# A change to a kernel

A Trainium2 kernel in raw Bass. Each change is traced through the code before it is run; then its result is given, and at the end why.

## The inputs

From the reference program:

~~~python
D_MODEL = 1024
BATCH = 1
SEQ = 256
DEPTH = 2
CHUNK = 64
N_A_LAYERS = DEPTH // 2
N_B_LAYERS = DEPTH - N_A_LAYERS
GMLP_BLOCK = 128
GMLP_WIDTH = D_MODEL
GMLP_GROUPS = 8
GMLP_GROUP_DIM = GMLP_WIDTH // GMLP_GROUPS
N_HEADS = 16
HEAD_DIM = D_MODEL // N_HEADS
LEFT_CHUNKS = 8
BAND = (LEFT_CHUNKS + 1) * CHUNK
PAD = LEFT_CHUNKS * CHUNK
REL_CLIP = 128
REL_SIZE = 2 * REL_CLIP + 1
D_FF = ((8 * D_MODEL // 3 + 127) // 128) * 128
CONV_WIDTH = 3
EPS = 1e-6
NEG_INF = -1e30
PLE_DIM = 256
SB_HEADS = 8
SB_HEAD_DIM = 64
SB_WIDTH = SB_HEADS * SB_HEAD_DIM
RW_HEADS = 8
RW_HEAD_DIM = 64
RW_WIDTH = RW_HEADS * RW_HEAD_DIM
RW_DECAY_LORA = 64
RW_AAA_LORA = 64
RW_GATE_LORA = 160
RW_GN_EPS = 64e-5
RW_IN = 3 * RW_WIDTH + RW_DECAY_LORA + RW_AAA_LORA + RW_GATE_LORA
HYB_IN = 3 * SB_WIDTH + RW_IN
HYB_OUT = SB_WIDTH + RW_WIDTH
MLA_HEADS = 16
MLA_NOPE = 64
MLA_ROPE = 32
MLA_V = 64
MLA_Q_RANK = 384
MLA_KV_RANK = 256
MLA_DOWN = MLA_Q_RANK + MLA_KV_RANK + MLA_ROPE
def setup_inputs(seed=0):
    out = dict(first_inputs(seed))
    for name, value in second_inputs(seed + 1).items():
        if name != "x":
            out[name + "_2"] = value
    return out
def setup_inputs(seed=0):
    import zlib
    import numpy as np
    out = dict(_drawn_inputs(seed))
    spreads = {}
    factors = {'a_v_norm_g': 5.007,
     'a_b_s': 7.592,
     'kv_norm_g': 8.0,
     'b_norm_g': 8.0,
     'f_conv_b': 5.26,
     'ffn_conv_b_2': 8.0,
     'ple_gate_norm_2': 5.866,
     'rw_a0_2': 4.227,
     'rw_k_k_2': 2.999,
     'rw_ln_w_2': 3.168,
     'rw_ln_b_2': 8.0,
     'mla_q_norm_2': 8.0,
     'mla_kv_norm_2': 5.198}
    for name, (base, spread) in spreads.items():
        noise = np.random.default_rng([zlib.crc32(name.encode()), seed]).standard_normal(out[name].shape)
        drawn = base * np.exp(spread * noise) if base else spread * noise
        out[name] = __import__('jax').numpy.asarray(drawn.astype(out[name].dtype))
    for name, factor in factors.items():
        out[name] = (out[name] * factor).astype(out[name].dtype)
    return out
~~~

## The kernel

This version passes the check below. Parts that the changes do not touch are left out, as marked.

~~~python
from contextlib import ExitStack
import numpy as np
import concourse.bass as bass
from concourse import mybir
F32 = mybir.dt.float32
F32R = mybir.dt.float32r
I32 = mybir.dt.int32
ALU = mybir.AluOpType
ACT = mybir.ActivationFunctionType
AX_X = mybir.AxisListType.X
P = 128
T = 256
D = 1024
KD = D // P
FF = 2816
KF = FF // P
PAIRS = KF // 2
CHUNK = 16 * P
RING = 4
AHEAD = 3
EPS = 1e-6
GN_EPS = 64e-5
NEG = -1e30
HCON = 6 * 128 + 6 * 64
HEADS = 16
RBLK = 4
RCH = 64
NRCH = T // RCH
MLA_SCALE = 96 ** -0.5
DECAY = -float(np.exp(np.float64(-0.5)))
_PLAN = [("gm_u", 2), ("gm_v", 4), ("gm_w", 2), ("gm_o", 4), ("up0", 22), ("dn0", 11),
         ("at_k", 4), ("at_q", 4), ("at_v", 4), ("at_o", 4), ("up1", 22), ("dn1", 11),
         ("hy", 14), ("hy_o", 4), ("up2", 22), ("dn2", 11), ("pl_p0", 1), ("pl_g0", 4),
         ("ml_d", 3), ("ml_k", 2), ("ml_v", 1), ("ml_q", 3), ("ml_o", 4),
         ("up3", 22), ("dn3", 11), ("pl_p1", 1), ("pl_g1", 4)]
C0, NCH = {}, 0
for _name, _n in _PLAN:
    C0[_name] = NCH
    NCH += _n
_VECS = [("a_norm", 8), ("a_vnorm", 8), ("kv_norm", 8), ("b_norm", 8), ("f_norm0", 8), ("f_norm1", 8),
         ("cw0", 132), ("cw1", 132), ("cb0", 44), ("cb1", 44), ("fin1", 8),
         ("at_norm0", 8), ("at_norm1", 8), ("ff_norm0", 8), ("ff_norm1", 8),
         ("cw2", 66), ("cw3", 66), ("cb2", 22), ("cb3", 22),
         ("pl_norm0", 8), ("pl_norm1", 8), ("pl_gnorm0", 8), ("pl_gnorm1", 8),
         ("rw_mu", 15), ("rw_a0", 4), ("rw_kk", 4), ("rw_ka", 4), ("rw_rk", 4), ("rw_lnw", 4), ("rw_lnb", 4),
         ("q_norm", 3), ("c_norm", 2), ("fin2", 8),
         ("eps", 1), ("gn_eps", 1), ("freq", 1), ("turn", 1), ("phase", 1), ("ln256", 1)]
VC, NV = {}, 0
# ... lines 49 to 65 stand in the diff
BESIDE = 8
def source(c):
    if c < 2:
        return c + 4
    if c < 6:
        return c - 2
    if C0["at_q"] <= c < C0["at_q"] + 4:
        return c + 4
    if C0["at_v"] <= c < C0["at_v"] + 4:
        return c - 4
    if c in (C0["hy"] + 9, C0["hy"] + 10):
        return 2 * C0["hy"] + 19 - c
    if C0["ml_d"] <= c < C0["ml_d"] + 3:
        return C0["ml_d"] + (c - C0["ml_d"] + 1) % 3
    if C0["ml_k"] <= c < C0["ml_q"]:
        return c + 3
    if C0["ml_q"] <= c < C0["ml_o"]:
        return c - 3
    return c
LOOPED = ((2, C0["at_q"] // RING), ((C0["at_o"] + RING - 1) // RING, (C0["hy"] + 9) // RING),
          ((C0["hy"] + 10) // RING + 1, C0["ml_d"] // RING),
          ((C0["ml_o"] + RING - 1) // RING, NCH // RING), (NCH, NCH))
BY_ACT = (0, 1, 2, 8, 9, 11, 13, 12, 14, 15, 16, 17, 19, 20, 21)
BY_DVE = (3, 4, 5, 6, 7, 8, 10, 14, 16, 18)
EVACS = {4: 2}
MADE_AT = {12: 13, 13: 12, 10: 11, 11: 10}
def build(nc, stream, x_t, vecs, wst, bsp, rel, hyc, w0, lora, mlc, pos, p_t, out):
    with ExitStack() as ctx:
        def sem(name):
            return ctx.enter_context(nc.semaphore(name))
        def sb(name, shape, dt=F32, where=ctx):
            return where.enter_context(nc.sbuf_tensor(name, shape, dt))
        raw = [sb(f"raw{i}", [P, CHUNK]) for i in range(RING)]
        w_hi = [sb(f"w_hi{i}", [P, CHUNK], F32R) for i in range(RING)]
        sb("lo_offset", [P, 32])
        w_lo = [sb(f"w_lo{i}", [P, CHUNK], F32R) for i in range(RING)]
        hT = sb("hT", [P, KD, T])
        vec = sb("vec", [P, NV])
        eye_ones = sb("eye_ones", [P, 2 * P])
        rs = sb("rs", [P, T])
# ... lines 106 to 110 left out
        with ExitStack() as ph:
            xt = sb("xt", [P, KD, T], where=ph)
            xA = sb("xA", [P, KD, 2, T], F32R, ph)
# ... lines 114 to 153 left out
            stats, heads_out = (at_st, ml_st), (xA, xB)
# ... lines 155 to 180 left out
        ps = ctx.enter_context(nc.psum_tensor("ps", [P, 8, 512], F32))
        eye, ones = eye_ones[:, 0:P], eye_ones[:, P:2 * P]
        def half(bank, h):
            return ps[:, bank, T * h:T * h + T]
# ... lines 185 to 201 left out
        chunk_used = sem("chunk_used")
# ... lines 203 to 205 left out
        h_updated = sem("h_updated")
        sq_made = sem("sq_made")
        ss_summed = sem("ss_summed")
        sq_added = sem("sq_added")
        sq_folded = sem("sq_folded")
        rs_made = sem("rs_made")
        gate_half, tail_sq = sem("gate_half"), sem("tail_sq")
# ... lines 213 to 217 left out
        raw_hi = sem("raw_hi")
        raw_lo = sem("raw_lo")
        raw_scaled = sem("raw_scaled")
        dve_own = sem("dve_own")
        act_own = sem("act_own")
# ... lines 223 to 276 left out
        def early_tile(n):
            return xB if n in (N_FF1, N_HY, N_ML) else xA
# ... lines 279 to 289 left out
        class Chunk:
            def __init__(self, first, it=None):
                self.first, self.it, self.slot = first, it, first % RING
            def count(self, more):
                return self.first + more if self.it is None else self.it * RING + (self.first + more)
            def landed(self):
                n = 16 * (self.first // RING + 1)
                return n if self.it is None else self.it * 16 + n
            def ahead(self):
                if self.it is None and self.first + AHEAD >= NCH:
                    return None
                return Chunk(self.first + AHEAD, self.it)
# ... lines 302 to 306 left out
        def wait_up(eng, g):
            if g in ends_chunk:
                eng.wait_ge(chunk_used, ends_chunk[g] + 1)
# ... lines 310 to 312 left out
        def _(sp):
# ... lines 314 to 341 left out
            for b in range(4):
                sp.wait_ge(xt_made, FINAL_XT + b + 1)
# ... lines 344 to 346 left out
        def _(pool):
# ... lines 348 to 361 left out
            pool.wait_ge(h_updated, 8)
# ... lines 363 to 377 left out
            pool.wait_ge(h_updated, 16)
            pool.dma_start(hcon[:], hyc[:, 2 * P:]).then_inc(hy_landed, 16)
            pool.dma_start(w0b, bass.AP(w0.tensor, 0, [[0, P], [1, 512]])).then_inc(hy_landed, 16)
            pool.wait_ge(x_lo_made, 5 * (OUT_HY + 1))
            pool.dma_start(lora_w[:], lora).then_inc(lora_landed, 16)
            add_squares(N_FF2)
            pool.wait_ge(h_updated, 20)
# ... lines 385 to 388 left out
            add_squares(N_PL0)
            add_squares(N_ML)
            add_squares(N_FF3)
            pool.wait_ge(h_updated, 32)
            pool.dma_start(pl_in[:], p_t[1]).then_inc(p_landed, 16)
            add_squares(N_PL1)
            add_squares(N_FIN2)
        @block.scalar
        def _(act):
            own = Own(act, act_own)
            def split_hi(c):
# ... lines 400 to 402 left out
                at_least(act, chunk_used, c.count(1 - RING))
# ... lines 404 to 413 left out
            def square(n, b, preload=True):
                if b == 0 and preload:
                    nc.scalar.preload_act_table_set("natural_log_exp_and_others")
                act.wait_ge(h_updated, 4 * (n - 1) + b + 1)
# ... lines 418 to 425 left out
            def root_norm(n):
                act.wait_ge(ss_summed, n + 1)
                inverse_root(rs[:], half(4, 0), D, rs_made)
# ... lines 429 to 432 left out
            def round_x(o, dst):
                for u in range(len(UNITS)):
                    round_unit(o, dst, u)
# ... lines 436 to 443 left out
            def ffn(f, n):
# ... lines 445 to 460 left out
                def pair(q, par, cu, cg, first=False, second=False):
# ... lines 462 to 467 left out
                    if both:
                        act.wait_ge(chunk_used, cu.count(1))
                        if first:
                            act.wait_ge(raw_scaled, SCALED_AT[n] + 1)
# ... lines 472 to 479 left out
                    act.wait_ge(chunk_used, cg.count(1))
                    if first:
                        act.wait_ge(raw_scaled, SCALED_AT[n] + 2)
# ... lines 483 to 508 left out
            def exponent(a, m):
                act.wait_ge(max_made, KD * a + m + 1)
                pr, st = probs[a][m % 3], stats[a]
                for i in range(2):
                    for t, (lo, hi) in enumerate(((0, P), (P, 384))):
# ... lines 514 to 558 left out
            def gelu(g):
                act.wait_ge(chunk_used, g + 1)
# ... lines 561 to 565 left out
                else:
                    act.wait_ge(raw_scaled, g + 1 if g < 2 else g - 3)
# ... lines 568 to 582 left out
            for u in range(4):
                round_unit(OUT_GATED, xB, u)
            gelu(7)
            round_unit(OUT_GATED, xB, 4)
            split_and_square("gm_o", N_FF0)
            round_x(OUT_FF0, xB)
# ... lines 589 to 593 left out
            round_x(OUT_KV, xB)
            early = EARLY[N_AT][1]
            for g in range(1, early):
                split_hi(Chunk(C0["at_k"] + g).ahead())
            def qkv_copy(g):
                act.wait_ge(chunk_used, C0["at_k"] + g + 1)
# ... lines 600 to 607 left out
            for g in range(5):
                if g >= early:
                    split_hi(Chunk(C0["at_k"] + g).ahead())
                else:
                    act.wait_ge(raw_scaled, SCALED_AT[N_AT] + g + 1)
                qkv_copy(g)
                if g == early - 1:
                    round_x(OUT_Q, xA)
# ... lines 616 to 655 left out
            round_x(OUT_FF1, xA)
# ... lines 657 to 667 left out
            inverse_root(rs[:], rs[:], 1, rs_made)
            split_hi(Chunk(c0 + 1).ahead())
            round_x(OUT_HY, xA)
# ... lines 671 to 690 left out
            def hy_copy(g):
                act.wait_ge(chunk_used, c0 + g + 1)
                if g < EARLY[N_HY][1]:
                    act.wait_ge(raw_scaled, SCALED_AT[N_HY] + g + 1)
# ... lines 695 to 783 left out
                           (20, 7), (21, 1)):
                copy_product(i, dst)
            for b in range(2):
                act.wait_ge(g_proj, b + 1)
                nc.scalar.activation(slot[4][:, 2 * b:2 * b + 2, :],
                                     ps[:, 3, :].rearrange("p (b t) -> p b t", b=2), ACT.Copy).then_inc(g_out, 1)
            act.wait_ge(ch_y, 1)
            for b in range(2):
                nc.scalar.activation(slot[12][:, 2 * b:2 * b + 2, :],
                                     ps[:, 4 + b, :].rearrange("p (b t) -> p b t", b=2), ACT.Copy).then_inc(y_made, 1)
            for b in range(2):
                act.wait_ge(yc_made, b + 1)
                nc.scalar.activation(slot[13][:, 2 * b:2 * b + 2, :], slot[12][:, 2 * b:2 * b + 2, :],
                                     ACT.Square).then_inc(y_sq, 1)
            for b in range(2):
                act.wait_ge(y_var, b + 1)
                own.mark(nc.scalar.activation(slot[14][:, 2 * b:2 * b + 2, :],
                                              ps[:, b, :].rearrange("p (b t) -> p b t", b=2), ACT.Ln,
                                              bias=col("gn_eps")))
                own.wait()
                nc.scalar.activation(slot[14][:, 2 * b:2 * b + 2, :], slot[14][:, 2 * b:2 * b + 2, :], ACT.Exp,
                                     scale=-0.5).then_inc(y_rstd, 1)
            for b in range(2):
                act.wait_ge(ro_made, b + 1)
                nc.scalar.activation(xB[:, 4 + 2 * b:6 + 2 * b, 0, :], slot[15][:, 2 * b:2 * b + 2, :],
                                     ACT.Copy).then_inc(ro_hi, 1)
            co = C0["hy_o"]
            nc.scalar.preload_act_table_set("natural_log_exp_and_others")
            split_hi(Chunk(co + 1).ahead())
            square(N_FF2, 0, preload=False)
            split_hi(Chunk(co + 2).ahead())
            for b in range(1, 4):
                square(N_FF2, b)
            split_hi(Chunk(co + 3).ahead())
            split_hi(Chunk(co + 4).ahead())
            root_norm(N_FF2)
# ... lines 820 to 829 stand in the diff
                    else:
                        act.wait_ge(chunk_used, c0 + 1)
                    nc.scalar.activation(pl_sq[:, 2 * b:2 * b + 2, :], ps[:, b, :].rearrange("p (b t) -> p b t", b=2),
                                         ACT.Square).then_inc(e_evac, 1)
                split_hi(Chunk(c0).ahead())
                act.wait_ge(e_ss, i + 1)
                inverse_root(pl_rb[:], half(5, 1), D, e_rs)
                for g in range(4):
                    c = Chunk(c0 + 1 + g)
                    if g < 3:
# ... lines 840 to 852 stand in the diff
                                         ACT.Sigmoid).then_inc(g_on, 1)
                    if g == 3:
                        nc.scalar.preload_act_table_set("natural_log_exp_and_others")
                    for b in ((), (0,), (1,), (2, 3))[g]:
                        square(n + 1, b, preload=False)
                split_hi(c.ahead())
                root_norm(n + 1)
            ple(0)
            c0 = C0["ml_d"]
            def split_nope_hi(c):
                act.wait_ge(raw_landed[c.slot], c.landed())
                act.wait_ge(chunk_used, c.count(1 - RING))
                nc.scalar.activation(packed(w_hi[c.slot]), nope(raw[c.slot]), ACT.Copy).then_inc(hi_made, 1)
            def latent(s):
                act.wait_ge(raw_scaled, SCALED_AT[N_ML] + s + 1)
                b, n = ((2, 2), (4, 1), (0, 2))[s]
                two = ps[:, s, 0:n * T].rearrange("p (b t) -> p b t", b=n)
                nc.scalar.activation(xt[:, b:b + n, :], two, ACT.Square).then_inc(c_evac, 1)
                for k, h in ((((2, 0),), (), ((0, 0), (1, 1)))[s]):
                    nc.scalar.activation(xA[:, k, 0, :], half(s, h), ACT.Copy, scale=col("q_norm", k)).then_inc(lq_hi, 1)
                if s < 2:
                    nc.scalar.activation(xA[:, 3 + s, 0, :], half(s, 1 - s), ACT.Copy,
                                         scale=col("c_norm", s)).then_inc(kv_hi, 1)
            def latent_roots():
                act.wait_ge(c_ss, 2)
                own.mark(nc.scalar.activation(ml_tok[:, 0:2], ps[:, 4, 0:2], ACT.Ln, bias=col("eps"), scale=1.0 / 384))
                own.mark(nc.scalar.activation(ml_tok[:, 2:4], ps[:, 4, 2:4], ACT.Copy))
                own.wait()
                nc.scalar.activation(ml_tok[:, 0:2], ml_tok[:, 0:2], ACT.Exp, scale=-0.5).then_inc(c_rs, 1)
            def v_copy(i):
                wait_up(act, 8 + i)
                t, n = divmod(i, 2)
                nc.scalar.activation(ml_v[:, t, 512 * n:512 * n + 512], ps[:, V_BANK[i], :], ACT.Copy,
                                     scale=ml_tok[:, 2 + t:3 + t]).then_inc(ml_evac, 1)
            def q_copy(m):
                wait_up(act, 12 + m)
# ... lines 889 to 945 left out
            split_and_square("ml_o", N_FF3)
            round_x(OUT_FF3, xB)
            ffn(3, N_FF3)
            ple(1)
        @block.vector
        def _(dve):
# ... lines 952 to 955 left out
            def split_lo(c):
                if c is None:
                    return
                dve.wait_ge(hi_made, c.count(1))
                nc.vector.tensor_tensor(w_lo[c.slot][:], raw[c.slot][:], w_hi[c.slot][:].bitcast(F32),
                                        ALU.subtract).then_inc(lo_made, 1)
            def root(n):
                dve.wait_ge(rs_made, n + 1)
# ... lines 964 to 995 left out
            def scale_x(o, dst, gain):
                for k in range(KD):
                    nc.vector.scalar_tensor_tensor(out=xt[:, k, :], in0=hT[:, k, :],
                                                   scalar=col(gain, k), in1=rs[:],
                                                   op0=ALU.mult, op1=ALU.mult).then_inc(xt_made, 1)
                    if k in rest_after:
                        rest_x(o, dst, rest_after[k])
                rest_x(o, dst, 4)
# ... lines 1004 to 1011 left out
            def scale_early(n, i, c, bank):
                dve.wait_ge(chunk_used, c + 1)
                two = ps[:, bank, :].rearrange("p (b t) -> p b t", b=2)
                nc.vector.tensor_tensor(two, two, rs[:].unsqueeze(1).broadcast_to([P, 2, T]),
                                        ALU.mult).then_inc(raw_scaled, 1)
            def add_quarter(b, bank):
                nc.vector.tensor_tensor(hT[:, 2 * b:2 * b + 2, :], hT[:, 2 * b:2 * b + 2, :],
                                        ps[:, bank, :].rearrange("p (b t) -> p b t", b=2),
                                        ALU.add).then_inc(h_updated, 1)
            def add_projection(name, n, banks=(4, 5, 6, 7)):
                for g in range(4):
                    split_lo(Chunk(C0[name] + g).ahead())
                    dve.wait_ge(chunk_used, C0[name] + g + 1)
# ... lines 1025 to 1030 left out
            def ffn(f, n):
# ... lines 1032 to 1049 left out
                def product(q, par):
# ... lines 1051 to 1054 left out
                    else:
                        up = ps[:, 2 * par, :].rearrange("p (b t) -> p b t", b=2)
                        if isinstance(q, int) and q == 0:
                            dve.wait_ge(raw_scaled, SCALED_AT[n] + 1)
# ... lines 1059 to 1065 left out
                def pair(q, par, cu, cg, first=False, second=False):
                    product_first = second and f == 2
                    if first:
                        for i in range(2):
                            scale_early(n, i, c0 + i, i)
# ... lines 1071 to 1107 left out
                for b in range(4):
                    if b < 3:
                        dve.wait_ge(down_bank, 3 * f + b + 1)
                    else:
                        dve.wait_ge(chunk_used, d0 + PAIRS)
# ... lines 1113 to 1127 left out
            def biased_max(a, m, bias, sign, by=None):
# ... lines 1129 to 1132 left out
                for i in range(2):
                    for t, (lo, hi) in enumerate(((0, P), (P, 384))):
# ... lines 1135 to 1144 left out
            def normalise(a, m):
# ... lines 1146 to 1148 left out
                for i in range(2):
                    for t, (lo, hi) in enumerate(((0, P), (P, 384))):
# ... lines 1151 to 1179 left out
            root(N_GM)
            for g in range(2):
                scale_early(N_GM, g, g, g)
# ... lines 1183 to 1199 left out
            scale_early(N_GM, 2, 6, 2)
            for k in range(KD):
                if k == 6:
                    scale_early(N_GM, 3, 7, 3)
# ... lines 1204 to 1216 left out
                if k in rest_after:
                    rest_x(OUT_GATED, xB, rest_after[k])
            rest_x(OUT_GATED, xB, 4)
            split_lo(Chunk(7).ahead())
            add_projection("gm_o", N_FF0)
            root(N_FF0)
            scale_x(OUT_FF0, xB, "f_norm0")
            ffn(0, N_FF0)
            root(N_AT)
            refine(rs[:], half(4, 0), D, at_pr[0][:, 0, 0:T])
            scale_x(OUT_KV, xB, "kv_norm")
            early = EARLY[N_AT][1]
            def at_max(m):
                biased_max(0, m, lambda i, t: at_bias[:, 2 * m + i, P * (1 - t):T], -1.0)
            scale_early(N_AT, 0, C0["at_k"], 0)
            scale_early(N_AT, 1, C0["at_k"] + 1, 1)
            split_lo(Chunk(C0["at_k"] + 1).ahead())
            scale_early(N_AT, 2, C0["at_k"] + 2, 2)
            dve.wait_ge(x_lo_made, 5 * OUT_Q)
            scale_x(OUT_Q, xA, "b_norm")
# ... lines 1237 to 1272 left out
            root(N_FF1)
            scale_x(OUT_FF1, xA, "f_norm1")
# ... lines 1275 to 1278 left out
            link(nc.vector.scalar_tensor_tensor(out=rs[:], in0=half(4, 1), scalar=1.0 / D, in1=fin_rs[:], op0=ALU.mult,
                                                op1=ALU.mult))
            nc.vector.tensor_tensor(rs[:], rs[:], fin_rs[:], ALU.mult).then_inc(fin_mean, 1)
            split_lo(Chunk(c0).ahead())
            nc.vector.tensor_scalar(om_mu[:], col("rw_mu", 0, 15), -1.0, 1.0, ALU.mult, ALU.add).then_inc(mu_ready, 1)
            root(N_HY)
            link(nc.vector.tensor_tensor(rs[:], rs[:], fin_rs[:], ALU.mult))
            scale_x(OUT_HY, xA, "at_norm0")
# ... lines 1287 to 1318 left out
            for g in range(3):
                scale_early(N_HY, g, c0 + g, g)
# ... lines 1321 to 1454 left out
            for b in range(2):
                dve.wait_ge(y_mean, b + 1)
                y = slot[12][:, 2 * b:2 * b + 2, :]
                nc.vector.tensor_tensor(y, y, ps[:, b, :].rearrange("p (b t) -> p b t", b=2), ALU.subtract).then_inc(yc_made, 1)
            dve.wait_ge(yc_made, 2)
            for k in range(RBLK):
                own.mark(nc.vector.scalar_tensor_tensor(out=slot[15][:, k, :], in0=slot[12][:, k, :],
                                                        scalar=col("rw_lnw", k), in1=slot[4][:, k, :], op0=ALU.mult,
                                                        op1=ALU.mult))
            dve.wait_ge(bonus_made, 6)
            for b in range(2):
                own.wait()
                dve.wait_ge(y_rstd, b + 1)
                y = slot[15][:, 2 * b:2 * b + 2, :]
                link(nc.vector.tensor_tensor(y, y, slot[14][:, 2 * b:2 * b + 2, :], ALU.mult))
                nc.vector.tensor_tensor(y, y, slot[9][:, 2 * b:2 * b + 2, :], ALU.add).then_inc(ro_made, 1)
            for b in range(2):
                dve.wait_ge(ro_hi, b + 1)
                nc.vector.tensor_tensor(xB[:, 4 + 2 * b:6 + 2 * b, 1, :], slot[15][:, 2 * b:2 * b + 2, :],
                                        xB[:, 4 + 2 * b:6 + 2 * b, 0, :].bitcast(F32), ALU.subtract).then_inc(ro_lo, 1)
            co = C0["hy_o"]
            for g in range(4):
                if g == 1 or g == 2:
                    split_lo(Chunk(co + g).ahead())
                dve.wait_ge(chunk_used, co + g + 1)
                if g == 0:
                    dve.wait_ge(fin_scaled, KD)
                add_quarter(g, 4 + g)
                if g:
                    rest_early(N_FF2, g - 1)
            rest_early(N_FF2, 3)
            fold_squares(N_FF2)
            split_lo(Chunk(co + 3).ahead())
            split_lo(Chunk(co + 4).ahead())
            root(N_FF2)
            scale_x(OUT_FF2, xB, "ff_norm0")
# ... lines 1491 to 1508 stand in the diff
                        own.wait()
                    added = nc.vector.tensor_tensor(pl_sq[:, to:to + 2, :], pl_sq[:, to:to + 2, :],
                                                    pl_sq[:, by:by + 2, :], ALU.add)
                    if by:
                        own.mark(added)
                added.then_inc(e_folded, 1)
                split_lo(Chunk(c0).ahead())
                dve.wait_ge(e_rs, i + 1)
                for k in range(KD):
                    own.mark(nc.vector.scalar_tensor_tensor(out=pl_e[:, k, :], in0=half(k // 2, k % 2),
# ... lines 1519 to 1531 stand in the diff
                                            ALU.add).then_inc(h_updated, 1)
                    if g == 1:
                        split_lo(Chunk(c0 + 3).ahead())
                    if i and g:
                        dve.wait_ge(h_updated, 4 * n + g + 1)
                        for k in (range(4), (4, 5))[g - 1]:
                            gained(k)
                    if n + 1 in EARLY and g:
                        rest_early(n + 1, g - 1)
                if n + 1 in EARLY:
                    rest_early(n + 1, 3)
                    fold_squares(n + 1)
                split_lo(c.ahead())
            ple(0)
            root(N_ML)
            c0 = C0["ml_d"]
            def split_nope_lo(c):
                dve.wait_ge(hi_made, c.count(1))
                nc.vector.tensor_tensor(packed(w_lo[c.slot]), nope(raw[c.slot]), packed(w_hi[c.slot]).bitcast(F32),
                                        ALU.subtract).then_inc(lo_made, 1)
            def rest_query(nth, k, s, h):
                dve.wait_ge(lq_hi, nth)
                nc.vector.scalar_tensor_tensor(out=xA[:, k, 1, :], in0=half(s, h), scalar=col("q_norm", k),
                                               in1=xA[:, k, 0, :].bitcast(F32), op0=ALU.mult,
                                               op1=ALU.subtract).then_inc(lq_lo, 1)
            def query_root():
                dve.wait_ge(c_rs, 2)
                y, tmp = ml_tok[:, 0:2], ml_tok[:, 4:6]
                link(nc.vector.tensor_tensor(tmp, y, y, ALU.mult))
                link(nc.vector.scalar_tensor_tensor(out=tmp, in0=ps[:, 4, 0:2], scalar=EPS * 384, in1=tmp, op0=ALU.add,
                                                    op1=ALU.mult))
                link(nc.vector.tensor_scalar(tmp, tmp, 0.5 / 384, -1.5, ALU.mult, ALU.add))
                link(nc.vector.tensor_tensor(y, y, tmp, ALU.mult))
            def k_scale(m):
                wait_up(dve, m)
                nc.vector.tensor_tensor(ml_k[:, m, :], half(K_BANK[m], 0), ml_rs[1], ALU.mult).then_inc(k_evac, 1)
# ... lines 1568 to 1577 left out
            scale_early(N_ML, 0, c0, 0)
            scale_early(N_ML, 1, c0 + 1, 1)
            for s in range(2):
                dve.wait_ge(kv_hi, s + 1)
                nc.vector.scalar_tensor_tensor(out=xA[:, 3 + s, 1, :], in0=half(s, 1 - s), scalar=col("c_norm", s),
                                               in1=xA[:, 3 + s, 0, :].bitcast(F32), op0=ALU.mult,
# ... lines 1584 to 1588 left out
            scale_early(N_ML, 2, c0 + 2, 2)
# ... lines 1590 to 1637 left out
            add_projection("ml_o", N_FF3, O_BANK)
            root(N_FF3)
            scale_x(OUT_FF3, xB, "ff_norm1")
            ffn(3, N_FF3)
            ple(1)
            own.wait()
            root(N_FIN2)
            for b in range(4):
                nc.vector.tensor_tensor(xt[:, 2 * b:2 * b + 2, :], pl_sq[:, 2 * b:2 * b + 2, :],
                                        rs[:].unsqueeze(1).broadcast_to([P, 2, T]), ALU.mult).then_inc(xt_made, 1)
        @block.tensor
        def _(pe):
# ... lines 1650 to 1679 left out
            def sum_folded(n):
                pe.wait_ge(sq_folded, FOLD_AT[n] + 1)
                plain(half(4, 0), ones, xt[:, 6, :], True, False)
                last = plain(half(4, 0), ones, xt[:, 7, :], False, True)
                if n == N_HY:
                    pe.wait_ge(fin_folded, 1)
                    plain(half(4, 1), ones, slot[2][:, 0, :], False, False)
                    last = plain(half(4, 1), ones, slot[2][:, 1, :], False, True)
                last.then_inc(ss_summed, 1)
            def wide_chunk(c, bank, x, ready=None, between={}, blocks=2):
                if c not in in_halves:
                    pe.wait_ge(lo_made, c.count(1))
                for k in range(KD):
                    if k in between:
                        between[k]()
                    if ready is not None:
                        ready(k, x_hi_made)
                        for part in range(2):
                            for b in range(blocks):
                                plain(half(bank, b), weight(c, 2 * k + b)[part], x[:, k, 0, :],
                                      k == 0 and b == 0 and part == 0, False)
                        ready(k, x_lo_made)
                        for b in range(blocks):
                            last = plain(half(bank, b), weight(c, 2 * k + b)[0], x[:, k, 1, :], False, k == KD - 1)
                        continue
                    for b in range(blocks):
                        last = three(half(bank, b), *weight(c, 2 * k + b), x[:, k, 0, :], x[:, k, 1, :],
                                     k == 0 and b == 0, k == KD - 1)
                last.then_inc(chunk_used, 1)
            def natural_chunk(c, bank, x, ready=None, between={}):
                pe.wait_ge(lo_made, c.count(1))
                for k in range(KD):
                    if k in between:
                        between[k]()
# ... lines 1714 to 1718 left out
                last.then_inc(chunk_used, 1)
            def x_ready(o):
                def ready(k, made):
                    for u, (lo, _) in enumerate(UNITS):
                        if lo == k:
                            pe.wait_ge(made, 5 * o + u + 1)
                return ready
            def early_ready(n):
                def ready(k, made):
                    if k % 2 == 0:
                        pe.wait_ge(raw_hi if made is x_hi_made else raw_lo, 4 * EARLY_AT[n] + k // 2 + 1)
                return ready
            def early_pair(n, ca, cb, at):
                x, ready = early_tile(n), early_ready(n)
                pe.wait_ge(lo_made, cb.count(1))
                for k in range(KD):
                    if k == at:
                        sum_folded(n)
                    ready(k, x_hi_made)
                    for bank, c in enumerate((ca, cb)):
# ... lines 1739 to 1743 left out
                    for bank, c in enumerate((ca, cb)):
                        for b in range(2):
                            last = plain(half(bank, b), weight(c, 2 * k + b)[0], x[:, k, 1, :], False, k == KD - 1)
                        if k == KD - 1:
                            last.then_inc(chunk_used, 1)
            def ffn(f, n, o, x=xB):
                c0, base, both = C0[f"up{f}"], PAIRS * f, f < 2
                up_used = up_conv if both else prod_made
                def pair(q, par, cu, cg, ready=None):
                    if ready is None:
                        pe.wait_ge(up_used, q + (base - 1))
                    wide_chunk(cu, 2 * par, x, ready)
                    if ready is None:
                        pe.wait_ge(gate_conv, q + (base - 1))
                    wide_chunk(cg, 2 * par + 1, x)
                def down(d, c, start=False, stop=False):
                    pe.wait_ge(lo_made, c.count(1))
# ... lines 1761 to 1771 left out
                    last.then_inc(chunk_used, 1)
                early_pair(n, Chunk(c0), Chunk(c0 + 1), 4)
                pair(1, 1, Chunk(c0 + 2), Chunk(c0 + 3), x_ready(o))
# ... lines 1775 to 1785 left out
            def project(name, x, ready):
                for g in range(4):
                    wide_chunk(Chunk(C0[name] + g), 4 + g, x, ready if g == 0 else None)
# ... lines 1789 to 1792 left out
            wide_chunk(in_halves[0], 0, xA, early_ready(N_GM), {4: lambda: pe.wait_ge(lo_made, 1)})
            pe.wait_ge(second_lo, 1)
            wide_chunk(in_halves[1], 1, xA, None, {4: lambda: pe.wait_ge(lo_made, 2)})
            def x_sums():
                pe.wait_ge(eye_landed, 16)
                sum_folded(N_GM)
# ... lines 1799 to 1810 left out
            natural_chunk(Chunk(2), 2, xA, None, {5: x_sums})
            natural_chunk(Chunk(3), 3, xA)
            pe.wait_ge(gm_evac, 1)
            natural_chunk(Chunk(4), 0, xA)
            pe.wait_ge(gm_evac, 2)
            natural_chunk(Chunk(5), 1, xA)
            pe.wait_ge(gm_evac, 3)
            wide_chunk(Chunk(6), 2, xA)
            pe.wait_ge(gm_evac, 4)
            wide_chunk(Chunk(7), 3, xA, None, {2: spatial_mix})
            pe.wait_ge(xt_made, 8 * OUT_GATED + 2)
            project("gm_o", xB, x_ready(OUT_GATED))
            ffn(0, N_FF0, OUT_FF0)
            def scores(m):
# ... lines 1825 to 1828 left out
                for i, r in enumerate(rows2):
                    plain(ps[:, 4 + i, 0:P], at_qT[r, m, 0:P], at_k[r, m, 0:P])
                for i, r in enumerate(rows2):
# ... lines 1832 to 1857 left out
            wide_chunk(Chunk(c0 + 2), 2, early_tile(N_AT))
            wide_chunk(Chunk(c0 + 3), 3, xB, x_ready(OUT_KV))
            pe.wait_ge(qkv_evac, 1)
            wide_chunk(Chunk(c0 + 4), 0, xA, x_ready(OUT_Q))
            pe.wait_ge(qkv_evac, 2)
            wide_chunk(Chunk(c0 + 5), 1, xA, None, {2: lambda: scores(0), 6: lambda: scores(1)})
            pe.wait_ge(qkv_evac, 5)
            wide_chunk(Chunk(c0 + 6), 0, xA, None, {4: lambda: turn(0, 0), 5: lambda: scores(2)})
            pe.wait_ge(qkv_evac, 6)
            wide_chunk(Chunk(c0 + 7), 1, xA, None, {2: lambda: turn(0, 1), 3: lambda: scores(3), 6: lambda: turn(0, 2)})
# ... lines 1868 to 1878 left out
            wide_chunk(Chunk(C0["at_o"]), 4, xA, ready_o, {2: lambda: mixes(6, 7)})
            for g in range(1, 4):
                wide_chunk(Chunk(C0["at_o"] + g), 4 + g, xA)
            ffn(1, N_FF1, OUT_FF1, xA)
# ... lines 1883 to 1935 left out
            for g in range(14):
                if g == 4:
                    pe.wait_ge(rs_made, N_HY + 1)
# ... lines 1939 to 1948 left out
                elif g < EARLY[N_HY][1]:
                    wide_chunk(Chunk(c0 + g), hy_bank(g), early_tile(N_HY))
                elif g >= 12:
                    natural_chunk(Chunk(c0 + g), hy_bank(g), xA, None, stick_in[g])
                else:
                    wide_chunk(Chunk(c0 + g), hy_bank(g), xA, x_ready(OUT_HY) if g == EARLY[N_HY][1] else None,
# ... lines 1955 to 2060 left out
            for c in range(NRCH):
# ... lines 2062 to 2066 left out
                elif c:
                    if c == 2:
                        pe.wait_ge(lo_made, co[3].count(1))
# ... lines 2070 to 2082 left out
                    for p, s, hf in each():
                        plain(ps[s, 2, 64 * p:64 * p + 64], tile(3, hf, p, c), u(p, s), stop=False)
                        last = plain(ps[s, 2, 64 * p:64 * p + 64], tile(5, hf, p, c), tile(6, hf, p, c), start=False)
                    last.then_inc(ch_s, 1)
                for p, s, hf in each():
                    out = ps[s, 4 + p // 2, T * (p % 2) + RCH * c:T * (p % 2) + RCH * c + RCH]
                    if c:
                        plain(out, state((c - 1) % 2, p, s), tile(0, hf, p, c), stop=False)
                    plain(out, u(p, s), tile(13, hf, p, c), start=c == 0, stop=False)
                    last = plain(out, tile(6, hf, p, c), tile(14, hf, p, c), start=False)
            last.then_inc(ch_y, 1)
            out_rows(3, 0)
            out_rows(3, 1)
            head_sums(0, 12, h_mean, y_mean, lambda b: pe.wait_ge(y_made, b // 2 + 1) if b % 2 == 0 else None)
            out_rows(3, 2)
            out_rows(3, 3)
            out_rows(0, 0)
            head_sums(0, 13, h_mean, y_var, lambda b: pe.wait_ge(y_sq, b // 2 + 1) if b % 2 == 0 else None)
            for k in range(1, 4):
                out_rows(0, k)
            for k in range(4):
                out_rows(1, k)
            for g in range(4):
                for k in range(4, KD):
                    if g == 0 and k % 2 == 0:
                        pe.wait_ge(ro_lo, k // 2 - 1)
                    last = out_rows(g, k)
                last.then_inc(chunk_used, 1)
            ffn(2, N_FF2, OUT_FF2)
            def last_gate(n, c):
                pe.wait_ge(lo_made, c.count(1))
                pe.wait_ge(h_updated, 4 * n + 1)
                for b, out in enumerate((half(5, 0), half(1, 0))):
                    for k in range(KD):
                        if b and k == 5:
                            square_sums(n + 1, (0, 2))
# ... lines 2119 to 2131 stand in the diff
                    if b % 2 and b < KD - 1:
                        last.then_inc(e_done, 1)
                last.then_inc(chunk_used, 1)
                def e_sums():
                    pe.wait_ge(e_folded, i + 1)
                    plain(half(5, 1), ones, pl_sq[:, 4, :], True, False)
                    plain(half(5, 1), ones, pl_sq[:, 5, :], False, True).then_inc(e_ss, 1)
                for g in range(4):
                    if g == 3:
                        pe.wait_ge(e_rs, i + 1)
# ... lines 2142 to 2149 stand in the diff
                plain(half(5, 0), ones, xt[:, 3, :], True, False)
                plain(half(5, 0), ones, xt[:, 4, :], False, True).then_inc(c_ss, 1)
            def token_sums():
                pe.wait_ge(k_evac, 1)
                for t in range(2):
                    plain(ps[:, 4, 2 + t:3 + t], ml_rs[1][:, P * t:P * t + P], eye[:, 0:1], t == 0, True)
                for t in range(2):
                    for k in range(3):
                        last = plain(ps[:, 4, t:t + 1], xt[:, k, P * t:P * t + P], ones[:, 0:1], False, k == 2)
                last.then_inc(c_ss, 1)
            c0 = C0["ml_d"]
            early_pair(N_ML, Chunk(c0), Chunk(c0 + 1), 5)
            wide_chunk(Chunk(c0 + 2), 2, early_tile(N_ML), None, {5: latent_sums})
            for m in range(KD):
                c = Chunk(C0["ml_k"] + m // 4)
                if m % 4 == 0:
                    pe.wait_ge(lo_made, c.count(1))
                if m == 0:
                    pe.wait_ge(kv_lo, 2)
                elif m == 1:
                    pe.wait_ge(kr_made, 1)
                elif m == 2:
                    pe.wait_ge(lq_lo, 1)
                    plain(half(6, 0), ml_fold[64:128, :], ml_kr[64:128, :]).then_inc(fold_done, 1)
                elif m == 4:
                    pe.wait_ge(lq_lo, 3)
                elif m >= 5:
                    pe.wait_ge(k_evac, m - 4)
                if m == 5:
                    pe.wait_ge(c_evac, 3)
                    token_sums()
                for k in range(2):
                    last = three(half(K_BANK[m], 0), *weight(c, 4 * k + m % 4), xA[:, 3 + k, 0, :], xA[:, 3 + k, 1, :], k == 0, k == 1)
                last.then_inc(chunk_used if m % 4 == 3 else up_done, 1)
            c = Chunk(C0["ml_v"])
            pe.wait_ge(lo_made, c.count(1))
            for i in range(4):
                t, n = divmod(i, 2)
                pe.wait_ge(k_evac, 4 + i)
                for k in range(2):
                    last = three_natural(ps[:, V_BANK[i], :], xA[:, 3 + k, 0, P * t:P * t + P], xA[:, 3 + k, 1, P * t:P * t + P],
                                         *weight(c, KD * k + 4 * n, 4), k == 0, k == 1)
                last.then_inc(chunk_used if i == 3 else up_done, 1)
            def q_pair(m):
# ... lines 2194 to 2200 left out
                for i in range(6 * m, 6 * m + 6):
                    (h, k), c = divmod(i, 3), Chunk(C0["ml_q"] + i // 16)
                    if i % 16 == 0:
                        pe.wait_ge(lo_made, c.count(1))
                    last = three(half(m % 2, h % 2), *weight(c, i % 16), xA[:, k, 0, :], xA[:, k, 1, :],
                                 k == 0 and h % 2 == 0, k == 2)
                    if i % 16 == 15:
                        last.then_inc(chunk_used, 1)
                if m < 7:
                    last.then_inc(up_done, 1)
            def ml_scores(m):
# ... lines 2212 to 2218 left out
                for (qlo, qhi), (lo, hi), keys in (((0, P), (0, P), P), ((P, T), (P, 384), T)):
                    for i, r in enumerate(rows2):
                        plain(ps[:, 4 + i, lo:hi], ml_q[r, m, qlo:qhi], ml_k[r, m, 0:keys], lo == 0, False)
                    for i, r in enumerate(rows2):
# ... lines 2223 to 2256 left out
            pe.wait_ge(lo_made, Chunk(C0["ml_o"]).count(1))
# ... lines 2258 to 2263 left out
            pe.wait_ge(lo_made, Chunk(C0["ml_o"] + 1).count(1))
# ... lines 2265 to 2277 left out
            for k in (6, 7):
                for g in range(2):
                    last = o_rows(g, (k,))
                    if k == 7:
                        last.then_inc(chunk_used, 1)
            for g in range(2, 4):
                wide_chunk(Chunk(C0["ml_o"] + g), O_BANK[g], xB)
            ffn(3, N_FF3, OUT_FF3)
# ... lines 2286 to 2308 left out
    after = (i[:, None] > i[None, :])
# ... lines 2310 to 2323 left out
def kernel(**inputs):
# ... lines 2325 to 2360 left out
    vecs = {
# ... lines 2362 to 2364 left out
        "at_norm0": a["attn_norm_2"][0], "at_norm1": a["attn_norm_2"][1], "ff_norm0": a["ffn_norm_2"][0],
        "ff_norm1": a["ffn_norm_2"][1], "cw2": a["ffn_conv_w_2"][0], "cw3": a["ffn_conv_w_2"][1],
        "cb2": a["ffn_conv_b_2"][0], "cb3": a["ffn_conv_b_2"][1], "pl_norm0": a["ple_norm_2"][0],
        "pl_norm1": a["ple_norm_2"][1], "pl_gnorm0": a["ple_gate_norm_2"][0], "pl_gnorm1": a["ple_gate_norm_2"][1],
# ... lines 2369 to 2401 left out
~~~

## The check

Each version is built for the chip and then run in the instruction-level simulator with its race detector on. The run must end, and the outputs must be finite and agree with the reference within bounds. A version can fail by a data race, a semaphore race, a deadlock, NaN or inf, wrong values, a read of memory that it has not written, or a refusal by the build. The simulator fills memory that was never written with NaN and refuses most reads of bytes that still belong to an earlier tile.

## Change 1, to the kernel above

~~~diff
--- before.py
+++ after.py
@@ -49,17 +49,18 @@
 for _name, _n in _VECS:
     VC[_name] = NV
     NV += _n
-OUT_GATED, OUT_FF0, OUT_KV, OUT_Q, OUT_FF1, OUT_HY, OUT_FF2, OUT_PL0, OUT_FF3, OUT_PL1 = range(10)
+OUT_GATED, OUT_FF0, OUT_KV, OUT_Q, OUT_FF1, OUT_HY, OUT_FF2, OUT_FF3 = range(8)
 N_GM, N_FF0, N_AT, N_FF1, N_HY, N_FF2, N_PL0, N_ML, N_FF3, N_PL1, N_FIN2 = range(11)
 EARLY = {N_GM: ("a_norm", 4), N_FF0: ("f_norm0", 2), N_AT: ("kv_norm", 3), N_FF1: ("f_norm1", 2), N_HY: ("at_norm0", 3),
-         N_FF2: ("ff_norm0", 2), N_ML: ("at_norm1", 3), N_FF3: ("ff_norm1", 2)}
+         N_FF2: ("ff_norm0", 2), N_PL0: ("pl_gnorm0", 4), N_ML: ("at_norm1", 3), N_FF3: ("ff_norm1", 2),
+         N_PL1: ("pl_gnorm1", 5)}
 EARLY_AT = {n: i for i, n in enumerate(EARLY)}
 SCALED_AT = {n: sum(c for m, (_, c) in EARLY.items() if m < n) for n in EARLY}
 FOLDED = tuple(range(N_FIN2))
 POOLED = {n: 2 if n in FOLDED else 1 for n in range(11)}
 ADDED_BY = {n: sum(POOLED[m] for m in range(n)) for n in range(11)}
 FOLD_AT = {n: i for i, n in enumerate(FOLDED)}
-FINAL_XT = 8 * 10
+FINAL_XT = 8 * 8
 GATE_BANK = (4, 6, 7, 5)
 K_BANK, V_BANK, O_BANK = (3, 7, 0, 1, 2, 3, 7, 0), (1, 2, 3, 7), (0, 1, 6, 7)
 UNITS = ((0, 1), (1, 2), (2, 4), (4, 6), (6, 8))
@@ -820,10 +821,9 @@
             round_x(OUT_FF2, xB)
             ffn(2, N_FF2)
             def ple(i):
-                n, o = (N_PL0, OUT_PL0) if i == 0 else (N_PL1, OUT_PL1)
+                n = N_PL1 if i else N_PL0
                 c0 = C0[f"pl_p{i}"]
                 square_norm(n)
-                round_x(o, xA)
                 for b in range(4):
                     if b < 3:
                         act.wait_ge(e_done, 3 * i + b + 1)
@@ -840,13 +840,13 @@
                         split_hi(c.ahead())
                     elif i:
                         square(n + 1, 2, preload=False)
-                        act.wait_ge(gate_half, 1)
+                        act.wait_ge(raw_scaled, SCALED_AT[n] + 4)
                         nc.scalar.activation(pl_sg[1][:, 0, :], half(5, 0), ACT.Sigmoid).then_inc(g_on, 1)
-                        act.wait_ge(chunk_used, c.count(1))
+                        act.wait_ge(raw_scaled, SCALED_AT[n] + 5)
                         nc.scalar.activation(pl_sg[1][:, 1, :], half(1, 0), ACT.Sigmoid).then_inc(g_on, 1)
                         nc.scalar.preload_act_table_set("natural_log_exp_and_others")
                         break
-                    act.wait_ge(chunk_used, c.count(1))
+                    act.wait_ge(raw_scaled, SCALED_AT[n] + g + 1)
                     if g >= 2:
                         act.wait_ge(h_updated, 4 * n + g - 1)
                     nc.scalar.activation(pl_sg[g % 2][:], ps[:, GATE_BANK[g], :].rearrange("p (b t) -> p b t", b=2),
@@ -1491,18 +1491,21 @@
             ffn(2, N_FF2)
             def gained(k):
                 own.mark(nc.vector.tensor_scalar(pl_sq[:, k, :], hT[:, k, :], col("fin2", k), None, ALU.mult))
-            def gate_tail(n):
-                for b in range(2):
+            def gate_tail(n, c):
+                for b, out in enumerate((half(5, 0), half(1, 0))):
+                    if b:
+                        dve.wait_ge(chunk_used, c.count(1))
+                    else:
+                        dve.wait_ge(gate_half, 1)
+                    nc.vector.tensor_tensor(out, out, rs[:], ALU.mult).then_inc(raw_scaled, 1)
                     dve.wait_ge(g_on, 8 + b)
                     link(nc.vector.tensor_tensor(pl_sg[1][:, b, :], pl_sg[1][:, b, :], pl_e[:, 6 + b, :], ALU.mult))
                     link(nc.vector.tensor_tensor(hT[:, 6 + b, :], hT[:, 6 + b, :], pl_sg[1][:, b, :], ALU.add))
                     nc.vector.tensor_tensor(xt[:, 6 + b, :], hT[:, 6 + b, :], hT[:, 6 + b, :], ALU.mult).then_inc(tail_sq, 1)
                     gained(6 + b)
             def ple(i):
-                n, o = (N_PL0, OUT_PL0) if i == 0 else (N_PL1, OUT_PL1)
+                n = N_PL1 if i else N_PL0
                 c0 = C0[f"pl_p{i}"]
-                root(n)
-                scale_x(o, xA, f"pl_gnorm{i}")
                 for evacs, to, by in ((2, 0, 2), (4, 4, 6), (4, 4, 0)):
                     dve.wait_ge(e_evac, 4 * i + evacs)
                     if by == 0:
@@ -1519,13 +1522,15 @@
                                                             scalar=col(f"pl_norm{i}", k), in1=pl_rb[:], op0=ALU.mult,
                                                             op1=ALU.mult))
                 own.wait()
+                root(n)
                 for g in range(4):
                     c = Chunk(c0 + 1 + g)
                     if g < 2:
                         split_lo(c.ahead())
                     if i and g == 3:
-                        gate_tail(n)
+                        gate_tail(n, c)
                         break
+                    scale_early(n, g, c0 + 1 + g, GATE_BANK[g])
                     dve.wait_ge(g_on, 4 * i + g + 1)
                     link(nc.vector.tensor_tensor(pl_sg[g % 2][:], pl_sg[g % 2][:], pl_e[:, 2 * g:2 * g + 2, :], ALU.mult))
                     nc.vector.tensor_tensor(hT[:, 2 * g:2 * g + 2, :], hT[:, 2 * g:2 * g + 2, :], pl_sg[g % 2][:],
@@ -2119,13 +2124,11 @@
                         last = three(out, *weight(c, 2 * k + b), xA[:, k, 0, :], xA[:, k, 1, :], k == 0, k == KD - 1)
                     last.then_inc(chunk_used if b else gate_half, 1)
             def ple(i):
-                n, o = (N_PL0, OUT_PL0) if i == 0 else (N_PL1, OUT_PL1)
+                n = N_PL1 if i else N_PL0
                 c = Chunk(C0[f"pl_p{i}"])
                 pe.wait_ge(p_lo, i + 1)
                 pe.wait_ge(lo_made, c.count(1))
                 for b in range(KD):
-                    if b == 4:
-                        sum_folded(n)
                     for k in range(2):
                         last = three(half(b // 2, b % 2), *weight(c, KD * k + b), pl_x[:, k, 0, :], pl_x[:, k, 1, :],
                                      k == 0, k == 1)
@@ -2142,8 +2145,8 @@
                         if i:
                             last_gate(n, Chunk(C0["pl_g1"] + 3))
                             break
-                    early = {3: e_sums} if g == 1 else {}
-                    wide_chunk(Chunk(C0[f"pl_g{i}"] + g), GATE_BANK[g], xA, x_ready(o) if g == 0 else None, early)
+                    between = ({3: lambda: sum_folded(n)}, {3: e_sums}, {}, {})[g]
+                    wide_chunk(Chunk(C0[f"pl_g{i}"] + g), GATE_BANK[g], xA, early_ready(n) if g == 0 else None, between)
             ple(0)
             def latent_sums():
                 pe.wait_ge(c_evac, 2)
~~~

### Trace

1. The diff, hunk by hunk.
 - Constants: OUT_PL0 and OUT_PL1 go. EARLY gains N_PL0 (4 scaled banks) and N_PL1 (5). FINAL_XT becomes 64. GATE_BANK = (4, 6, 7, 5) is an unchanged context line.
 - ACT `ple`: `round_x(o, xA)` goes. The sigmoid waits move from chunk_used or gate_half to raw_scaled.
 - DVE `gate_tail`: now waits gate_half or chunk_used, then multiplies half(5,0) or half(1,0) by rs and increments raw_scaled.
 - DVE `ple`: `root(n)` moves after the pl_e products, `scale_x` goes, and `scale_early(n, g, c0 + 1 + g, GATE_BANK[g])` comes in.
 - PE `ple`: `sum_folded(n)` leaves the pl_p chunk (b == 4) and becomes the `between` hook of gate 0 at k == 3. Gate 0 now uses `early_ready(n)`.

2. Renumbering. The remaining scale_x outputs are GATED, FF0, KV, Q, FF1, HY, FF2 and FF3, eight of them at 8 increments of xt_made each, so 64 = FINAL_XT. OUT_HY keeps index 5, so `pool.wait_ge(x_lo_made, 5 * (OUT_HY + 1))` is unmoved. OUT_FF3 is now 7, and `5 * o + u + 1` starts at 36, right after the seven earlier outputs (35). This closes.

3. raw_scaled counts. SCALED_AT is the sum over earlier norms: N_PL0 = 4+2+3+2+3+2 = 16, N_ML = 20, N_FF3 = 23, N_PL1 = 25. In ple(0) the DVE makes 4 increments (17 to 20) and ACT waits for 17, 18, 19, 20. In ple(1) three scale_early calls give 26 to 28 and gate_tail gives 29 and 30. ACT waits SCALED_AT+4 = 29 before the sigmoid of half(5,0) and 30 before that of half(1,0). All of these increments come from the DVE, in its program order. This closes.

4. Does gate 0 find its operand? `early_tile(N_PL0)` is xA, and EARLY_AT[N_PL0] = 6, so early_ready waits raw_hi and raw_lo from 25 up. Those increments would come from `square` (lines 418 to 425) and from the vector `ffn` tail (1113 to 1127); both are left out, and nothing is concluded from them. In the printed part, `if n + 1 in EARLY and g: rest_early(n + 1, g - 1)` shows the membership test in use inside ple. As to overwriting: the last printed reader of xA before the new write is early_pair of N_FF2, since ffn(2) otherwise reads the default xB.

5. Can the new order of waits close a cycle? DVE `root(n)` needs rs_made, which needs ss_summed, which PE increments inside gate 0 at k == 3. Gate 0 needs xA and lo_made, not rs. The DVE first waits e_rs; that needs e_ss, from gate 1 at k == 3 on PE. PE reaches gate 1 without waiting for the DVE's scale of gate 0, since banks 4 and 6 differ. ACT runs square_norm, the e squares, `split_hi(Chunk(c0).ahead())`, then waits e_ss. `Chunk(c0).ahead()` is c0+3, whose ring slot is freed by chunk c0, which PE finished before gate 0. No cycle appears in the printed lines.

6. Where does the norm sum land? `sum_folded` is printed whole: `plain(half(4, 0), ones, xt[:, 6, :], True, False)`, then `plain(half(4, 0), ones, xt[:, 7, :], False, True)`, then `last.then_inc(ss_summed, 1)`. For n = N_PL0 it writes bank 4, columns 0 to 255, opening with a start.

7. Where does gate 0 land? `wide_chunk(Chunk(C0["pl_g0"] + 0), GATE_BANK[0], xA, ...)` has bank 4. With `ready` set, each k runs, for both parts and b = 0, 1, `plain(half(bank, b), ..., k == 0 and b == 0 and part == 0, False)`, so half(4,0) and half(4,1) accumulate over k = 0 to 7. The hook runs at the top of trip 3: `if k in between: between[k]()`. Is the bank the same? Yes: GATE_BANK[0] = 4.

8. Trips by hand. k = 0: start in half(4,0), the rest of the bank following. k = 1, 2: both halves accumulate. k = 3: sum_folded's start overwrites half(4,0) with the square sum and, by the Trainium skill's page on PSUM, clears the written bits of the whole 2 KiB bank. half(4,0) loses k = 0 to 2. After that, trip 3's first product into half(4,1) finds clear bits and overwrites, so half(4,1) loses k = 0 to 2 as well. half(4,0) then adds k = 3 to 7 on top of the square sum. The gate's pre-activation in blocks 0 and 1 is wrong, even with no timing involved.

9. Who reads the sum, and what orders it? ACT: `act.wait_ge(ss_summed, n + 1)`, then `inverse_root(rs[:], half(4, 0), D, rs_made)`, as root_norm prints it. square_norm's own lines (within 418 to 425) are left out, but half(4,0) is the only place where sum_folded puts the value. After the ss_summed increment, PE goes straight on to trip 3's `plain(half(4, 0), ...)`. Its waits there and in trips 4 to 7 are raw_hi and raw_lo alone; no rs_made wait is among the lines of wide_chunk, early_ready or ple. So ACT's read of half(4,0) and PE's later writes to the same bytes are unordered. The same page says that two engines in one bank and quadrant at once raise a collision.

10. Did the former order protect this? Before, sum_folded ran at b == 4 of pl_p, in banks 0 to 3, and gate 0 waited on `x_ready(o)`. That depended on round_x and on scale_x, which came after `root(n)`, hence after the ACT read. The change removes exactly that chain from gate 0, and puts nothing else between the read and the writes.

11. Remaining places. e_sums uses half(5,1) during gate 1 in bank 6: disjoint. pl_e reads banks 0 to 3, which gates 0 to 2 do not touch. gate_tail's half(1,0) comes after PE's h_updated wait of 4n+1, which follows the pl_e reads. The n+1 squares come after h_updated, so after rs_made and the sum's read of xt[:, 6] and xt[:, 7]. ple(1) repeats the bank 4 fault.

12. Weighing. Two faults share one cause: the norm sum goes to bank 4 in the middle of gate 0's accumulation in bank 4. The overwritten partial sums would give wrong values at the end of the run. The unordered ACT read against PE writes is present on every schedule, and is met first, during ple(0), with the race detector on. The forecast is a data race on PSUM bank 4, with wrong values as the second possibility.

Verdict before the run: it fails with a data race (chance of passing: 3 in 100).

### Result

The version failed with a data race.

~~~text
PsumBankConflict: PSUM bank conflict (core 0): Activation READ(ps) and the earlier PE WRITE(ps) both use PSUM bank 4, partitions 0-31, and nothing orders them: the earlier instruction is PE instruction #8205 and engine Activation is only synchronized with PE instructions through #8186.
Prior Instruction I-11792 :  PE Matmult wait:S[raw_hi]>=28 out=[dt.float32@ps_set+2048:[[4096, 128], [1, 256]]] in=[dt.float32r@xA_set+3072:[[4096, 128], [1, 256]], dt.float32r@w_hi2_set+1536:[[2048, 128], [1, 128]]] start_tensor_calc=False stop_tensor_calc=False tile_size=(128, 128) tile_position=(0, 0) 
Current Instruction I-1913 : ACT Activation wait:S[ss_summed]>=7 out=[dt.float32@rs_set:[[256, 128], [1, 256]]] in=[dt.float32@ps_set+2048:[[4096, 128], [1, 256]], dt.float32@vec_set+700:[[706, 128], [1, 1]], 0.0009765625, 0] func=ActivationFunctionType.Ln  update:S[act_own]++1
~~~

## Trying a fix

Steps 8 and 9 found both halves of this: PE #8205, waiting raw_hi>=28, writes half(4, 0) while Activation reads it after ss_summed>=7, synchronized through #8186. The sum needs another bank. half(5, 0) is idle until gate 3, and e_folded orders e_sums after that read.

~~~diff
--- before.py
+++ after.py
@@ -427,5 +427,5 @@
             def root_norm(n):
                 act.wait_ge(ss_summed, n + 1)
-                inverse_root(rs[:], half(4, 0), D, rs_made)
+                inverse_root(rs[:], half(5 if n in (N_PL0, N_PL1) else 4, 0), D, rs_made)
             def round_unit(o, dst, u):
                 lo, hi = UNITS[u]
@@ -1684,7 +1684,8 @@
             in_halves = Chunk(0), Chunk(1)
             def sum_folded(n):
+                total = half(5 if n in (N_PL0, N_PL1) else 4, 0)
                 pe.wait_ge(sq_folded, FOLD_AT[n] + 1)
-                plain(half(4, 0), ones, xt[:, 6, :], True, False)
-                last = plain(half(4, 0), ones, xt[:, 7, :], False, True)
+                plain(total, ones, xt[:, 6, :], True, False)
+                last = plain(total, ones, xt[:, 7, :], False, True)
                 if n == N_HY:
                     pe.wait_ge(fin_folded, 1)
~~~

Gate 0 keeps bank 4 to itself, so its partial sums survive. ACT reads bank 5 before its e_evac increments, and e_sums waits for the fold behind them; gate 3 comes later still. No count changes. The risks are that square_norm, whose lines are left out, likely calls root_norm but might read half(4, 0) itself, and that a left-out part of square or of the vector ffn hides a second fault. Passing is likelier than not. Chance of passing: 82 in 100.

The patched version passed the check.

The run confirms the new home of the sum, also for the forecast's open guess that the left-out `square_norm` calls `root_norm`: no read stayed at half(4, 0) to race. The patch cures the fault in both `ple` calls, adds no wait and gives up no printed overlap. That bank 5's earlier readers are done rests on left-out lines of ffn and was tested only by this run; the patched version was not run on a chip.

## Why change 1 failed

The deciding rule, from the Trainium skill's PSUM page: accesses by two engines to one bank and quadrant must be ordered, whatever columns they touch. Formerly `x_ready(o)` made gate 0 follow scale_x, hence `root(n)`, hence the read.

A chip's results would be harmed (not run): overlap raises PSUM_COLLISION, and sum_folded's start destroys partial sums of k = 0 to 2 whatever the timing.

The trace in hindsight. Forecast and cause right. Steps 6 to 9 decided it. Step 2 wrongly counts GATED among the `scale_x` outputs: its xT is made in a loop of its own, and the printed lines call `scale_x` for the other seven only. The count of eight outputs, and FINAL_XT = 64, do not depend on that name. Step 5 is also false in "whose ring slot is freed by chunk c0". With AHEAD = 3 and RING = 4, chunk c0+3 reuses the slot of c0-1; `at_least(act, chunk_used, c.count(1 - RING))` asks for c0, meaning chunks 0 to c0-1 are used. Its finding of no cycle does not change. Step 9 left square_norm's unseen lines open; the message shows the Ln read of half(4,0), settling that. Step 4 left the unseen raw_hi producers open. Step 8's second fault, overwritten partial sums, is absent from the patched version, whose norm sum goes to bank 5 while gate 0 stays in bank 4.

To carry over. When a reduction is moved into the middle of another accumulation, compare the PSUM banks of both, and check that the matmul engine waits for the reduction's reader before it writes that bank again, especially where an operand wait that implied this order has been removed.
